# A change to a kernel

A Trainium2 kernel in Tile. Each change is traced through the code before it is run; then its result is given, and at the end why.

## The inputs

From the reference program:

~~~python
D_MODEL = 1024
BATCH = 1
SEQ = 512
DEPTH = 1
SSM_HEADS = 16
SSM_HEAD_DIM = 64
SSM_WIDTH = SSM_HEADS * SSM_HEAD_DIM
SSM_GROUPS = 2
SSM_STATE = 128
CONV_WIDTH = 4
CHUNK = 128
CONV_DIM = SSM_WIDTH + 2 * SSM_GROUPS * SSM_STATE
ATT_HEADS = 16
ATT_HEAD_DIM = 64
ATT_WIDTH = ATT_HEADS * ATT_HEAD_DIM
Q_BLOCK = 128
MIX_WIDTH = SSM_WIDTH + ATT_WIDTH
D_FF = 4 * D_MODEL
SPLITS = [SSM_WIDTH,
          SSM_WIDTH + CONV_DIM,
          SSM_WIDTH + CONV_DIM + SSM_HEADS,
          SSM_WIDTH + CONV_DIM + SSM_HEADS + ATT_WIDTH,
          SSM_WIDTH + CONV_DIM + SSM_HEADS + 2 * ATT_WIDTH,
          SSM_WIDTH + CONV_DIM + SSM_HEADS + 3 * ATT_WIDTH]
IN_COLS = SPLITS[-1] + ATT_HEADS
DEEPNORM_ALPHA = (2.0 * DEPTH) ** 0.25
DEEPNORM_BETA = (8.0 * DEPTH) ** -0.25
LN_EPS = 1e-5
RMS_EPS = 1e-5
HEAD_DIM = 64
N_Q_HEADS = 8
N_KV_HEADS = 2
Q_REP = N_Q_HEADS // N_KV_HEADS
ATTN_WIDTH = N_Q_HEADS * HEAD_DIM
KV_WIDTH = N_KV_HEADS * HEAD_DIM
WINDOW = 128
def setup_inputs(seed=0):
    out = dict(first_inputs(seed))
    for name, value in second_inputs(seed + 1).items():
        if name != "x":
            out[name + "_2"] = value
    return out
def setup_inputs(seed=0):
    import zlib
    import numpy as np
    out = dict(_drawn_inputs(seed))
    spreads = {}
    factors = {'conv_b': 6.241,
     'ln1_b': 2.981,
     'ln2_b': 3.117,
     'b_in_2': 3.012,
     'sinks_2': 50.595,
     'ln_v_g_2': 5.92,
     'ln_v_b_2': 25.869,
     'b_spatial_2': 4.199,
     'b_router_2': 3.664,
     'b_gate_2': 8.0,
     'b_up_2': 8.0,
     'b_down_2': 6.376,
     'ln2_b_2': 2.851,
     'b_out_2': 2.905}
    for name, (base, spread) in spreads.items():
        noise = np.random.default_rng([zlib.crc32(name.encode()), seed]).standard_normal(out[name].shape)
        drawn = base * np.exp(spread * noise) if base else spread * noise
        out[name] = __import__('jax').numpy.asarray(drawn.astype(out[name].dtype))
    for name, factor in factors.items():
        out[name] = (out[name] * factor).astype(out[name].dtype)
    return out
~~~

## The kernel

This version passes the check below. Parts that the changes do not touch are left out, as marked.

~~~python
import math
from contextlib import ExitStack
import numpy as np
import concourse.bass as bass
import concourse.tile as tile
from concourse import mybir
from concourse.masks import make_identity
from concourse._compat import with_exitstack
F32 = mybir.dt.float32
F32R = mybir.dt.float32r
BF16 = mybir.dt.bfloat16
I32 = mybir.dt.int32
U32 = mybir.dt.uint32
AF = mybir.ActivationFunctionType
OP = mybir.AluOpType
AX = mybir.AxisListType
PSUM = bass.MemoryType.PSUM
DRAM = bass.MemoryType.DRAM
P = 128
T = 512
D = 1024
NH = 16
ALPHA = 2.0 ** 0.25
EPS = 1e-5
NEG = -1e30
E = 32
COLS = {}
# ... lines 28 to 33 left out
NCOL = _n
class K:
    pass
def bcast_rows(ap, n):
    return ap.partition_broadcast(n)
@with_exitstack
def tile_kernel(ctx, tc, I, out, dbg=None):
    nc = tc.nc
    dve, act, pool, pe, sp = nc.vector, nc.scalar, nc.gpsimd, nc.tensor, nc.sync
    def dump(name, ap, idx=None):
        if dbg and name in dbg:
            d = dbg[name] if idx is None else dbg[name][idx]
            sp.dma_start(d, ap)
    const = ctx.enter_context(tc.tile_pool(name="const", bufs=1))
    dram = ctx.enter_context(tc.tile_pool(name="dram", bufs=1, space=DRAM))
    early = ExitStack()
    wring = early.enter_context(tc.tile_pool(name="wring", bufs=1))
    keep = early.enter_context(tc.tile_pool(name="keep", bufs=1))
    cols = const.tile([P, NCOL], F32, name="cols")
    sp.dma_start(cols, I["cols"])
    def col(name, j=0, parts=P):
        o, w = COLS[name]
        return cols[:parts, o + j:o + j + 1]
    ident = const.tile([P, P], F32, name="ident")
    make_identity(nc, ident)
    ones = const.tile([P, P], F32, name="ones")
    dve.memset(ones, 1.0)
    epsc = const.tile([P, 1], F32, name="epsc")
    dve.memset(epsc, EPS)
    iota_e = const.tile([P, E], F32, name="iota_e")
    pool.iota(iota_e, pattern=[[1, E]], base=0, channel_multiplier=0, allow_small_or_imprecise_dtypes=True)
    iota_r = const.tile([P, P], BF16, name="iota_r")
    pool.iota(iota_r, pattern=[[1, P]], base=1, channel_multiplier=0, allow_small_or_imprecise_dtypes=True)
    iota_p = const.tile([P, 1], F32, name="iota_p")
    pool.iota(iota_p, pattern=[[0, 1]], base=0, channel_multiplier=1, allow_small_or_imprecise_dtypes=True)
    strict = const.tile([P, P], BF16, name="strict")
# ... lines 70 to 72 left out
    onesb = const.tile([P, P], BF16, name="onesb")
    pool.memset(onesb, 1.0)
    mod = const.tile([P, 48], F32, name="mod")
    modp = const.tile([P, 48], F32, name="modp")
    fcol = const.tile([P, 16], F32, name="fcol")
    ysr = [keep.tile([P, T + 4], F32, name=f"ys{j}") for j in range(8)]
    ys = [t[:, 4:] for t in ysr]
    def load_w(src, shape=(8, P)):
        w = wring.tile([P, *shape], F32, name="wraw", tag="wraw", bufs=3)
        sp.dma_start(w, src)
        return w
    def split_w(w, shape=(8, P)):
        h = wring.tile([P, *shape], F32R, name="wh", tag="wh", bufs=2)
        l = wring.tile([P, *shape], F32R, name="wl", tag="wl", bufs=2)
        act.copy(h, w)
        dve.tensor_sub(l, w, h.bitcast(F32))
        return h, l
    def mm3(ps, wh, wl, xh, xl, first, last):
        pe.matmul(ps, wh, xh, start=first, stop=False)
        pe.matmul(ps, wh, xl, start=False, stop=False)
        pe.matmul(ps, wl, xh, start=False, stop=last)
    side = []
    def pump(n=1):
        for _ in range(n):
            while side:
                try:
                    next(side[0])
                    break
                except StopIteration:
                    side.pop(0)
    def drain():
        while side:
            pump()
    def chain(*gens):
        for g in gens:
            yield from g
    def mix(a_, b_, nb):
        live = [a_, b_]
        while live:
            for g, n in ((a_, 1), (b_, nb)):
                for _ in range(n):
                    if g in live:
                        try:
                            next(g)
                        except StopIteration:
                            live.remove(g)
                            continue
                        yield
    def proj(src, ps, xh, xl, rate=0, gen=None, at=()):
        wh, wl = split_w(load_w(src))
        n = len(xh)
        for k in range(n):
            mm3(ps, wh[:, k], wl[:, k], xh[k], xl[k], k == 0, k == n - 1)
            pump(rate)
            if k in at:
                next(gen, None)
    def col_sums(ps, o, acc):
        for c in range(4):
            pe.matmul(ps[:, o + c:o + c + 1], acc[:, c * P:(c + 1) * P], ones[:, :1], start=True, stop=True)
    def row_bcast(ps, cl):
        for c in range(4):
            pe.transpose(ps[:, c * P:(c + 1) * P], cl[:, c:c + 1].to_broadcast([P, P]), ident)
    def rms_rstd(pool_, bankf, acc, dst):
        ps = bankf("prms")
        col_sums(ps, 0, acc)
        c4 = pool_.tile([P, 4], F32, name="rmsc", tag="rmsc", bufs=2)
        act.activation(c4, ps[:, :4], AF.Sqrt, bias=epsc, scale=1.0 / D)
        dve.reciprocal(c4, c4)
        yield
        ps = bankf("prms")
        row_bcast(ps, c4)
        act.copy(dst, ps)
    class Norm:
        def __init__(self, pool_, bankf):
            self.pool, self.bank = pool_, bankf
            self.S = pool_.tile([P, T], F32, name="nS")
            self.Q = pool_.tile([P, T], F32, name="nQ")
            self.m0 = pool_.tile([P, T], F32, name="nm0")
        def add(self, j, r):
# ... lines 152 to 160 left out
            t = self.pool.tile([P, T], F32, name="nt", tag="nt", bufs=2)
# ... lines 162 to 164 left out
        def finish(self):
            ps = self.bank("pns")
            col_sums(ps, 0, self.S)
            col_sums(ps, 4, self.Q)
            c = self.pool.tile([P, 12], F32, name="nc")
            dve.tensor_scalar(c[:, :8], ps[:, :8], 1.0 / D, None, op0=OP.mult)
            dve.tensor_mul(c[:, 8:], c[:, :4], c[:, :4])
            dve.tensor_sub(c[:, 4:8], c[:, 4:8], c[:, 8:])
            act.activation(c[:, 4:8], c[:, 4:8], AF.Sqrt, bias=epsc)
            dve.reciprocal(c[:, 4:8], c[:, 4:8])
            dve.scalar_tensor_tensor(c[:, 8:], c[:, :4], -1.0, c[:, 4:8], op0=OP.mult, op1=OP.mult)
            self.r, self.m = self.bank("pnr"), self.bank("pnm")
            row_bcast(self.r, c[:, 4:8])
            row_bcast(self.m, c[:, 8:])
        def norm(self, r):
            dve.tensor_mul(r, r, self.r)
            dve.tensor_add(r, r, self.m)
    ph = ExitStack()
    hp_ = ph.enter_context(tc.tile_pool(name="hp", bufs=1, side="right"))
    pbc = ExitStack()
    bcp = pbc.enter_context(tc.tile_pool(name="bcp", bufs=1))
    pps = ExitStack()
    pp = pps.enter_context(tc.tile_pool(name="ps1", bufs=8, space=PSUM))
    def bank(name, parts=P):
        return pp.tile([P, T], F32, name=name, tag="bank")
    csil = const.tile([P, D], F32, name="csil", tag="csil")
    sp.dma_start(csil[:, None, :], I["c"].partition_broadcast(P))
    act.activation(csil, csil, AF.Silu)
    def ada(pool_, j):
        if pool_ is None:
            w = wring.tile([P, D], F32, name="wada", tag="wraw", bufs=3)
        else:
            w = pool_.tile([P, D], F32, name="wada", tag="wada", bufs=2)
        sp.dma_start(w, I["w_ada"][j])
        dve.scalar_tensor_tensor(w, w, 1.0, csil, op0=OP.mult, op1=OP.mult, accum_out=mod[:, j:j + 1])
        o = COLS["b_ada"][0]
        dve.tensor_add(mod[:, j:j + 1], mod[:, j:j + 1], cols[:, o + j:o + j + 1])
        dve.tensor_scalar(modp[:, j:j + 1], mod[:, j:j + 1], 1.0, None, op0=OP.add)
    hH = [hp_.tile([P, T], F32R, name=f"hH{k}") for k in range(8)]
    hL = [hp_.tile([P, T], F32R, name=f"hL{k}") for k in range(8)]
    with tc.tile_pool(name="pa0", bufs=1) as pa:
        pxs = [bank("pxs") for _ in range(8)]
        for k in range(8):
            ada(pa, 8 + k)
            ada(pa, k)
            xk = pa.tile([P, T], F32, name="xk", tag="xk", bufs=2)
# ... lines 211 to 217 left out
    upper = bcp.tile([P, P], F32, name="upper")
    dve.memset(upper, 1.0)
    pool.affine_select(upper, upper, pattern=[[1, P]], compare_op=OP.is_ge, fill=0.0, base=0, channel_multiplier=-1)
    cmask = bcp.tile([P, P], F32, name="cmask")
    dve.memset(cmask, 0.0)
    pool.affine_select(cmask, cmask, pattern=[[1, P]], compare_op=OP.is_ge, fill=NEG, base=0, channel_multiplier=-1)
    bcr = [bcp.tile([P, T + 4], F32, name=f"bc{j}") for j in range(4)]
    bc = [t[:, 4:] for t in bcr]
    sqs = keep.tile([P, T], F32, name="sqs")
    sqa = keep.tile([P, T], F32, name="sqa")
    dt = bcp.tile([P, 64], F32, name="dt")
    dt3 = dt.rearrange("p (c h) -> p c h", c=4)
    cs = bcp.tile([P, 256], F32, name="cs")
    cs3 = cs[:, :128].rearrange("p (c h) -> p c h", c=4)
    tot3 = cs[:, 128:].rearrange("p (c h) -> p c h", c=4)
    etot = bcp.tile([P, 64], F32, name="etot")
    etot3 = etot.rearrange("p (c h) -> p c h", c=4)
    dte = bcp.tile([P, 64], F32, name="dte")
    dte3 = dte.rearrange("p (c h) -> p c h", c=4)
    rowd = dram.tile([32, T], F32, name="rowd")
    zs = {}
    def add_sq(pool_, acc, y, j):
        if j == 0:
            act.square(acc, y)
        else:
            t = pool_.tile([P, T], F32, name="sqt", tag="sqt", bufs=1)
            act.square(t, y)
            pool.tensor_add(acc, acc, t)
    def zproj(j, rate):
        ps = bank("pz")
        proj(I["w_z"][j], ps, hH, hL, rate)
        zs[j] = keep.tile([P, T], F32, name="zs", tag="zs", bufs=4)
        act.activation(zs[j], ps, AF.Silu)
    pf_ctx = ExitStack()
    pf = pf_ctx.enter_context(tc.tile_pool(name="pf", bufs=1, reuse_waits="tile"))
    ND = 34
    def dt_chain(pd):
        def small(name, w=128):
            return pf.tile([P, w], F32, name=name)
        u_t = pf.tile([32, T], F32, name="u_t", tag="u_t")
# ... lines 258 to 307 left out
        rows = pf.tile([32, T], F32, name="rows", tag="u_t")
# ... lines 309 to 312 left out
    def conv(j, raw, last=False):
        t = pf.tile([P, T], F32, name="cvt", tag="cvt", bufs=2)
        dve.tensor_scalar(t, raw[:, 1:1 + T], cols[:, cvw + 4 * j:cvw + 4 * j + 1], col("conv_b", j),
                          op0=OP.mult, op1=OP.add)
        yield
        for w in range(1, 4):
            dst = raw[:, 4:] if w == 3 else t
            dve.scalar_tensor_tensor(dst, raw[:, 1 + w:1 + w + T], cols[:, cvw + 4 * j + w:cvw + 4 * j + w + 1], t,
                                     op0=OP.mult, op1=OP.add)
            yield
# ... lines 323 to 327 left out
    wsm = wring.tile([P, 8, 32], F32, name="wsm", tag="wraw", bufs=3)
    sp.dma_start(wsm, I["w_dtf"])
    wsh = wring.tile([P, 8, 32], F32R, name="wsh", tag="wh", bufs=2)
    wsl = wring.tile([P, 8, 32], F32R, name="wsl", tag="wl", bufs=2)
# ... lines 332 to 343 left out
    ya = [keep.tile([P, T], F32, name=f"ya{j}", tag=f"ya{j}") for j in range(8)]
    fox = {}
    def fox_s(j, b):
# ... lines 347 to 349 left out
        cumb = pf.tile([P, T], F32, name="cumb", tag="cumb", bufs=2)
        sp.dma_start(cumb[:, None, :], rowd[16 + h:17 + h, :].partition_broadcast(P))
        cumd = pf.tile([P, 4, P], F32, name="cumd", tag="cumd", bufs=2)
# ... lines 353 to 355 left out
        for qb in range(4):
# ... lines 357 to 361 left out
            pr = pf.tile([P, nk], F32, name=f"pr{qb}", tag=f"pr{qb}", bufs=3)
            mx = pf.tile([P, 4], F32, name="mx", tag="mx", bufs=8)
# ... lines 364 to 375 left out
    def fox_v(j, b):
# ... lines 377 to 381 left out
        def tr(kb):
            n = T - kb * P
            ps = bank("ppt")
            for qb in range(kb, 4):
                pe.transpose(ps[:, (qb - kb) * P:(qb - kb + 1) * P], prs[qb][:, kb * P:(kb + 1) * P], ident)
            ph_ = pf.tile([P, n], F32R, name=f"pH{kb}", tag=f"pH{kb}", bufs=1)
            pl_ = pf.tile([P, n], F32R, name=f"pL{kb}", tag=f"pL{kb}", bufs=1)
            act.copy(ph_, ps[:, :n])
            dve.tensor_sub(pl_, ps[:, :n], ph_.bitcast(F32))
            pts[kb] = (ph_, pl_)
        def pv(kb):
            pe.matmul(yp[:, kb * P:], vt[:, kb, b, :], pts[kb][0], start=kb == 0, stop=False, skip_group_check=True)
            pe.matmul(yp[:64, kb * P:], vt[:, kb, b, :64], pts[kb][1], start=False, stop=kb == 3,
                      skip_group_check=True)
# ... lines 396 to 403 left out
        t = pf.tile([64, T], F32, name="yt", tag="yt", bufs=2)
# ... lines 405 to 409 left out
    def qkv(j, rate):
# ... lines 411 to 413 left out
        vf = pf.tile([P, T], F32, name="vf", tag="vf", bufs=1)
# ... lines 415 to 418 left out
        qA = [pf.tile([P, T], F32R, name=f"qA{b}", tag=f"qA{b}", bufs=2) for b in range(2)]
        kA = [pf.tile([P, T], F32R, name=f"kA{b}", tag=f"kA{b}", bufs=2) for b in range(2)]
        kL = pf.tile([P, T], F32R, name="kL", tag="kL", bufs=2)
        vt = pf.tile([P, 4, 2, P], F32R, name="vt", tag="vt", bufs=3)
# ... lines 423 to 460 left out
    px = px_ctx.enter_context(tc.tile_pool(name="px", bufs=1, reuse_waits="tile"))
    yaH = [px.tile([P, T], F32R, name=f"yaH{k}") for k in range(8)]
    yaL = [px.tile([P, T], F32R, name=f"yaL{k}") for k in range(8)]
    xc = [px.tile([P, D], F32, name=f"xc{c}") for c in range(4)]
    st = [px.tile([P, D], F32, name=f"st{c}") for c in range(3)]
    cbt = [px.tile([P, 4, P], F32, name=f"cbt{g}") for g in range(2)]
    def ssm_prep():
# ... lines 468 to 474 left out
        btok = [px.tile([P, 4, P], F32, name=f"btok{g}", tag=f"dec{g}") for g in range(2)]
# ... lines 476 to 488 left out
        def h8(ap):
            return ap.rearrange("p (h d) -> p h d", h=8)
        for c in range(4):
            xes = []
            for hf in range(2):
# ... lines 494 to 500 left out
                if c < 3:
                    xe = px.tile([P, 512], F32, name="xe", tag="csb", bufs=4)
# ... lines 503 to 516 left out
    def ssm_pair(j):
        g = j // 4
        work = []
        for b in range(2):
            h = 2 * j + b
            csb = px.tile([P, T], F32, name="csb", tag="csb", bufs=4)
            sp.dma_start(csb[:, None, :], rowd[h:h + 1, :].partition_broadcast(P))
            dec = px.tile([P, 4, P], F32, name="dec", tag=f"dec{b}", bufs=1)
# ... lines 525 to 550 left out
    def split_ya():
        for i in range(8):
            w = col("att_w", i)
            act.mul(yaH[i], ya[i], w)
            dve.scalar_tensor_tensor(yaL[i], ya[i], w, yaH[i].bitcast(F32), op0=OP.mult, op1=OP.subtract)
            dump("ya", ya[i], i)
            yield
# ... lines 558 to 563 left out
    pr2 = ctx.enter_context(tc.tile_pool(name="pr2", bufs=1, side="right", reuse_waits="tile"))
    def big(name, i):
        return pr2.tile([P, D], F32, name=name, tag=f"big{i}")
# ... lines 567 to 577 left out
    t2 = [t2b[i // 2][:, (i % 2) * T:(i % 2 + 1) * T] for i in range(8)]
# ... lines 579 to 586 left out
    pn = pn_ctx.enter_context(tc.tile_pool(name="pn", bufs=1, reuse_waits="tile"))
    n1 = Norm(pn, bank)
    with tc.tile_pool(name="p2", bufs=1, reuse_waits="tile") as p2:
        rss = p2.tile([P, T], F32, name="rss")
        ysH = [p2.tile([P, T], F32R, name=f"ysH{k}") for k in range(8)]
        ysL = [p2.tile([P, T], F32R, name=f"ysL{k}") for k in range(8)]
# ... lines 593 to 597 left out
        for ob in range(8):
            xa = p2.tile([P, T], F32, name="xa", tag="xa", bufs=2)
# ... lines 600 to 616 left out
    pff = pff_ctx.enter_context(tc.tile_pool(name="pff", bufs=1, reuse_waits="tile"))
    ff = ya + ys + [pff.tile([P, T], F32, name=f"ff{f}") for f in range(16)]
    def relu2(f, ps):
        act.activation(ff[f], ps, AF.Relu)
        act.square(ff[f], ff[f])
    with tc.tile_pool(name="pfi", bufs=1, reuse_waits="tile") as pfi:
        h2H = [pfi.tile([P, T], F32R, name=f"h2H{k}") for k in range(8)]
        h2L = [pfi.tile([P, T], F32R, name=f"h2L{k}") for k in range(8)]
        pb8 = [bank("pff") for _ in range(6)]
        for k in range(8):
            n1.norm(x1[k])
            act.activation(h2H[k], x1[k], AF.Identity, bias=fcol[:, 8 + k:9 + k], scale=fcol[:, k:k + 1])
            t = pfi.tile([P, T], F32, name="h2t", tag="h2t", bufs=2)
# ... lines 630 to 646 left out
    with tc.tile_pool(name="pfo", bufs=1, reuse_waits="tile") as pfo:
        def ff_k(k):
            fh = pfo.tile([P, T], F32R, name="fh", tag="fh", bufs=5)
            fl = pfo.tile([P, T], F32R, name="fl", tag="fl", bufs=5)
            act.copy(fh, ff[k])
            dve.tensor_sub(fl, ff[k], fh.bitcast(F32))
            return fh, fl
        def ff_end(j, ps):
            t = pfo.tile([P, T], F32, name="xa1", tag="xa1", bufs=2)
            act.mul(t, x1[j], ALPHA)
            dve.scalar_tensor_tensor(x1[j], ps, modp[:, 40 + j:41 + j], t, op0=OP.mult, op1=OP.add)
            n2.add(j, x1[j])
# ... lines 659 to 680 left out
    sb = pm_ctx.enter_context(tc.tile_pool(name="p4", bufs=1, reuse_waits="tile"))
    pin_ctx = ExitStack()
    pin = pin_ctx.enter_context(tc.tile_pool(name="pin", bufs=1, reuse_waits="tile"))
    m2 = sb.tile([P, 2, 2 * P], F32, name="m2")
# ... lines 685 to 689 left out
    snk = sb.tile([P, 8], F32, name="snk")
    sp.dma_start(snk[:, None, :], I["sinks"].partition_broadcast(P))
    wr = pr2.tile([P, 8, E], F32, name="wr")
    brow = pr2.tile([P, E], F32, name="brow")
# ... lines 694 to 696 left out
    for i in range(2):
        ln12.append(pr2.tile([P, D], F32, name="ln12", tag="wada", bufs=2))
        sp.dma_start(ln12[i][:, None, :], I["ln12"][i:i + 1].partition_broadcast(P))
    iota_pt = pr2.tile([P, 1], F32, name="iota_pt")
    dve.tensor_scalar(iota_pt, iota_p, float(T), None, op0=OP.add)
    tv = pr2.tile([P, 4, E, 6], BF16, name="tv")
# ... lines 703 to 706 left out
    selr = pr2.tile([P, E], F32R, name="selr")
    ident4 = ident.rearrange("p (a e) -> p a e", a=4)
    selt = sb.tile([P, 2, E], F32, name="selt")
    dve.tensor_add(selt, ident4[:, :2], ident4[:, 2:])
    dve.tensor_add(selr, selt[:, 0], selt[:, 1])
    b0 = wring.tile([P, D], F32, name="b0", tag="wraw", bufs=3)
    bgu = const.tile([P, D], F32R, name="bgu", tag="csil")
# ... lines 714 to 720 left out
    lnv = sb.tile([P, 2, 512], F32, name="lnv")
    sp.dma_start(lnv.rearrange("p a b -> p (a b)")[:, None, :], I["lnv"].partition_broadcast(P))
    wsp = sb.tile([P, 8, P], F32, name="wsp")
# ... lines 724 to 726 left out
    bsp = sb.tile([P, 4, P], F32, name="bsp")
    sp.dma_start(bsp, I["b_sp"])
    bq = sb.tile([P, 4], F32, name="bq")
    o2 = COLS["b_in2"][0]
    dve.tensor_scalar(bq, cols[:, o2:o2 + 4], 0.125, None, op0=OP.mult)
    x2H = [pin.tile([P, T], F32R, name=f"x2H{k}") for k in range(8)]
    x2L = [pin.tile([P, T], F32R, name=f"x2L{k}") for k in range(8)]
# ... lines 734 to 744 left out
    kd = [sb.tile([P, T], F32, name=f"kd{i}") for i in range(2)]
    sg_ = [sb.tile([P, T], F32, name=f"sg{k}") for k in range(4)]
    vt2 = sb.tile([P, 4, P], F32, name="vt2")
    gel = [sb.tile([P, T], F32, name="gf", tag="gf", bufs=4) for _ in range(4)]
    qt2, ug = ya[:4], ya[4:]
    mixH = {}
    mixL = [keep.tile([P, T], F32R, name=f"mixL{i}", tag="zs", bufs=4) for i in range(4)]
    for i in (2, 3):
        t = pr2.tile([P, D], F32R, name=f"mixL{2 * i}", tag=f"big{i}")
        mixL += [t[:, :T], t[:, T:]]
    def mix_h(j):
        mixH[j] = keep.tile([P, T], F32R, name=f"mixH{j}", tag=f"ya{j}")
        return mixH[j]
# ... lines 758 to 761 left out
    vf = pin.tile([P, T], F32, name="vf2", tag="pr2", bufs=3)
# ... lines 763 to 767 left out
    def v_tok():
        ps = bank("pvt2")
        for c in range(4):
            pe.transpose(ps[:, c * P:(c + 1) * P], vf[:, c * P:(c + 1) * P], ident)
        dve.tensor_copy(vt2, ps.rearrange("p (c n) -> p c n", c=4))
        yield
    def att_s(j, b, n0, box):
# ... lines 775 to 777 left out
        pr = pin.tile([P, 2, 2 * P], F32, name="pr2", tag="pr2", bufs=3)
# ... lines 779 to 785 left out
        s_ = pin.tile([P, 8], F32, name="st2", tag="st2", bufs=4)
# ... lines 787 to 802 left out
    def att_v(j, b, n0, box, yp):
# ... lines 804 to 809 left out
        pt = pin.tile([P, 4, P], F32, name="pt2", tag="pt2", bufs=2)
# ... lines 811 to 821 left out
        box, yps = [], {}
# ... lines 823 to 835 left out
    def gate_j(j):
# ... lines 837 to 840 left out
        gx = pin.tile([P, 8, 64], F32, name="gx", tag="gx", bufs=2)
        gq = pin.tile([P, 8, 64], F32, name="gq", tag="gq", bufs=1)
        gs = pin.tile([P, 2, 8], F32, name="gs", tag="gs", bufs=2)
# ... lines 844 to 888 left out
    NR1, NR = 11, 14
    er1 = ctx.enter_context(tc.tile_pool(name="er1", bufs=1, side="right", reuse_waits="tile"))
    sm = ctx.enter_context(tc.tile_pool(name="t2s", bufs=1, side="right", reuse_waits="tile"))
    raws = []
    PRE, PS = 4, 18
    def raw_order():
        def mat(name, e):
            for kk in range(4):
                yield name, e, kk
        for i in range(E + 1):
            if i < E:
                yield from mat("w_gate", i)
                yield from mat("w_up", i)
            if i > 0:
                yield from mat("w_down", i - 1)
    regs = {}
    raw_it = raw_order()
    ring = list(range(NR))
    def raw_tile():
        ring.append(ring.pop(0))
        return (er1 if ring[-1] < NR1 else sb).tile([P, 2, D], F32, name="eraw", tag=f"eraw{ring[-1]}")
    def raw_dma(raw, name, e, kk, late=False):
        last = e == E - 1
        if e >= PRE:
# ... lines 913 to 915 left out
        src = I[name][bass.ds(e, 1), kk * 256:(kk + 1) * 256, :]
        src = src.rearrange("a (k p) f -> p (a k) f", p=P)
# ... lines 918 to 924 left out
    def top_up(n, late=False):
        while len(raws) < n:
            item = next(raw_it, None)
            if item is None:
                return
            raw = raw_tile()
            raw_dma(raw, *item, late)
            raws.append(raw)
    hd = dram.tile([T, D], F32, name="hd")
    accd = dram.tile([T + P, D], F32, name="accd")
    pso = [[bank("po2") for hf in range(2)] for c in range(4)]
    def out2_res(c):
        for hf in range(2):
            for k in range(4):
                pe.matmul(pso[c][hf][:, k * P:(k + 1) * P], x2[4 * hf + k][:, c * P:(c + 1) * P], ident,
                          start=False, stop=False, skip_group_check=True)
    def out2(k, c, w):
        tk = slice(c * P, (c + 1) * P)
        for hf in range(2):
            s_ = slice(hf * 512, (hf + 1) * 512)
            for i, (a_, b_) in enumerate(((mixH, w[0]), (mixL, w[0]), (mixH, w[1]))):
                pe.matmul(pso[c][hf], a_[k][:, tk], b_[:, s_], start=k == 0 and i == 0, stop=k == 7 and i == 2,
                          skip_group_check=True)
# ... lines 948 to 958 left out
    def out2_end(c):
        for k in (6, 7):
            out2(k, c, wo[k])
    NV = 6
    top = sm.tile([P, 4, 8], F32, name="top")
    tix = sm.tile([P, 4, 8], U32, name="tix")
    tif = sm.tile([P, 4, 4], F32, name="tif")
    lg = sm.tile([P, 4, E], F32, name="lg")
    oh = sm.tile([P, 16, E], BF16, name="oh")
    sel = sm.tile([P, 4, E], F32, name="sel")
    selb = sm.tile([P, 4, E], BF16, name="selb")
    posm = sm.tile([P, 4, E], F32, name="posm")
    gates = sm.tile([P, 4, E], F32, name="gates")
    cnt = sm.tile([P, E], F32, name="cnt")
    ht = [None] * 4
    mvs = [sm.tile([P, 3], F32, name=f"mv{c}") for c in range(4)]
    def ln3_stats(c):
        bs = sm.tile([P, 2, 6], F32, name="bs", tag="bs", bufs=2)
        mv = mvs[c]
        for hf in range(2):
            dve.bn_stats(bs[:, hf], pso[c][hf])
        dve.bn_aggr(mv[:, :2], bs)
        act.activation(mv[:, 1:2], mv[:, 1:2], AF.Sqrt, bias=epsc)
        dve.reciprocal(mv[:, 1:2], mv[:, 1:2])
        dve.scalar_tensor_tensor(mv[:, 2:3], mv[:, 0:1], -1.0, mv[:, 1:2], op0=OP.mult, op1=OP.mult)
# ... lines 984 to 998 left out
    def route(c):
        hTc = sm.tile([P, 8, P], F32, name="hTc", tag="up" if c % 2 else "gt")
        for q in range(2):
            ps = bank("pht")
            for k in range(4):
                kk = 4 * q + k
                pe.transpose(ps[:, k * P:(k + 1) * P], ht[c][:, kk * P:(kk + 1) * P], ident)
            act.copy(hTc[:, 4 * q:4 * q + 4], ps.rearrange("p (k n) -> p k n", k=4))
        ps = bank("plg")
# ... lines 1008 to 1027 left out
    sb = ctx.enter_context(tc.tile_pool(name="t2", bufs=1, reuse_waits="tile"))
# ... lines 1029 to 1045 left out
    pg = ctx.enter_context(tc.tile_pool(name="t2ps", bufs=1, space=PSUM, reuse_waits="tile"))
    idxg = sb.tile([P, E + 1], I32, name="idxg")
    idxs = sb.tile([P, E + 1], I32, name="idxs")
    gsl = sb.tile([P, E + 1], F32, name="gsl")
    def slot_tok(ps, n, ig, is_):
        pv = sb.tile([P, n, 3], F32, name="pvi", tag=f"pvi{n}", bufs=2)
        t = sb.tile([P, 3, n], F32, name="tmpi", tag=f"tmpi{n}", bufs=2)
        dve.tensor_copy(pv, ps)
        dve.tensor_add(t[:, 0], pv[:, :, 0], pv[:, :, 1])
        dve.tensor_copy(ig, t[:, 0])
        dve.tensor_scalar(t[:, 2], pv[:, :, 2], -1.0, 1.0, op0=OP.mult, op1=OP.add)
        dve.scalar_tensor_tensor(is_, t[:, 2], iota_pt, t[:, 0], op0=OP.mult, op1=OP.add)
    def slot_gate(ps, n, gc):
        pv = sb.tile([P, n, 3], F32, name="pvg", tag=f"pvg{n}", bufs=2)
        dve.tensor_copy(pv, ps)
        dve.tensor_add(gc, pv[:, :, 0], pv[:, :, 1])
        dve.tensor_add(gc, gc, pv[:, :, 2])
    def onehot(at):
        oh = sb.tile([P, 4, P], BF16, name="ohr", tag="ohr", bufs=2)
        for c in range(4):
            dve.tensor_scalar(oh[:, c], iota_r, at[:, c:c + 1], None, op0=OP.is_equal)
        return oh
    def idx_group(g0, n, at=None, to=None):
        ps = pg.tile([P, n, NV], F32, name="pidx", tag="pt", bufs=1)
        for e in range(g0, g0 + n):
            oh = onehot((posm if e < PRE else posP)[:, :, e] if at is None else at)
            for c in range(4):
                pe.matmul(ps[:, e - g0], oh[:, c], tv[:, c, e], start=c == 0, stop=c == 3)
        sl = slice(g0, g0 + n) if to is None else slice(to, to + 1)
        slot_tok(ps[:, :, 0:3], n, idxg[:, sl], idxs[:, sl])
        slot_gate(ps[:, :, 3:6], n, gsl[:, sl])
    posP = sb.tile([P, 4, E], F32, name="posP")
    selP = sb.tile([P, E], F32R, name="selP")
    permi = sb.tile([P, E], I32, name="permi")
    mx = sb.tile([P, E], F32, name="mx")
    def split_gates(lo, hi, src):
        d_ = sm.tile([P, 4, E], F32, name="gd3", tag="up")[:, :, lo:hi]
        for q in range(3):
            src_ = src[:, :, lo:hi] if q == 0 else d_
            dve.tensor_copy(tv[:, :, lo:hi, 3 + q], src_)
            if q < 2:
                dve.tensor_sub(d_, src_, tv[:, :, lo:hi, 3 + q])
    def exchange():
        w = sm.tile([P, 16, E], F32, name="xw", tag="gt")
        perm, keep, xe, t, gatP = w[:, 0], w[:, 1], w[:, 2], w[:, 4:8], w[:, 8:12]
        dve.tensor_scalar(perm, cnt, float(P), -1024.0, op0=OP.is_gt, op1=OP.mult)
        dve.tensor_add(perm, perm, iota_e)
        dve.tensor_reduce(xe[:, 0:1], perm[:, PRE:], axis=AX.X, op=OP.min)
        dve.tensor_scalar(xe[:, 1:2], xe[:, 0:1], 0.0, None, op0=OP.is_lt)
        dve.scalar_tensor_tensor(xe[:, 0:1], xe[:, 0:1], 1024.0 - PS, xe[:, 1:2], op0=OP.add, op1=OP.mult)
# ... lines 1096 to 1103 left out
        mb, kb = (m_[:, None, :].to_broadcast([P, 4, E]) for m_ in (mx, keep))
        for src, dst in ((posm, posP), (gates, gatP)):
            dve.tensor_mul(t, src, mb)
            dve.tensor_reduce(xe[:, 4:8], t, axis=AX.X, op=OP.add)
            dve.tensor_mul(t, src[:, :, PS:PS + 1].to_broadcast([P, 4, E]), mb)
            dve.tensor_mul(dst, src, kb)
            dve.tensor_add(dst, dst, t)
            dve.tensor_copy(dst[:, :, PS], xe[:, 4:8])
        split_gates(PRE, E, gatP)
    ns = [0]
    def split_k(raw_k):
        h = sb.tile([P, D], F32R, name="eh", tag="eh", bufs=4)
        l = sb.tile([P, D], F32R, name="el", tag="el", bufs=4)
        act.copy(h, raw_k)
        (pool if ns[0] < 4 else dve).tensor_sub(l, raw_k, h.bitcast(F32))
        ns[0] += 1
        return h, l
    want, cap, lent = [0], [NR], []
    def ring_slot(i, shape, dtype=F32):
        return (er1 if i < NR1 else sb).tile(shape, dtype, name="lent", tag=f"eraw{i}")
    def give_back(i):
        ring.insert(0, i)
        cap[0] += 1
    def ring_k(k):
        if k % 2 == 0:
            box["raw"] = raws.pop(0)
        yield box["raw"][:, k % 2]
        if k % 2:
            if want[0]:
                want[0] -= 1
                cap[0] -= 1
                lent.append(ring.pop(0))
            top_up(cap[0])
    def slow_k(name, er):
        def get(k):
            raw = big("rawk", k % 2)
            sp.dma_start(raw[:, None, :], I[name][bass.ds(er, 1), k * P:(k + 1) * P, :].rearrange("a p f -> p a f"))
            yield raw
        return get
    def expert_mm(xs, pss, bias=None, sel_=None, mid=None, get=ring_k):
        if bias is not None:
            r = slice(64 * bias, 64 * bias + 64)
            for ps in pss:
                for hf in range(2):
                    pe.matmul(ps[:, hf], sel_[r].to_broadcast([64, P]), bgu[r, hf * 512:(hf + 1) * 512],
                              start=True, stop=False)
        for k in range(8):
            for go in (mid or {}).get(k, ()):
                go()
            for raw in get(k):
                h, l = split_k(raw)
            for (xh, xl), ps in zip(xs, pss):
                for hf in range(2):
                    s_ = slice(hf * 512, (hf + 1) * 512)
                    pe.matmul(ps[:, hf], xh[:, k], h[:, s_], start=k == 0 and bias is None, stop=False)
                    pe.matmul(ps[:, hf], xl[:, k], h[:, s_], start=False, stop=False)
                    pe.matmul(ps[:, hf], xh[:, k], l[:, s_], start=False, stop=k == 7)
    places = {"AH": (sb, "AH"), "AL": (sb, "AL"), "BH": (pr2, "big2"), "BL": (pr2, "big3")}
    def operand(name):
        pool_, tag = places[name]
        return pool_.tile([P, 8, P], F32R, name=name, tag=tag)
    def transposed(src, tag, scale=1.0, cuts=1):
        ps = pg.tile([P, 8, P], F32, name="pt_", tag="pt", bufs=1)
        h, l = [operand(tag + n) for n in "HL"] if isinstance(tag, str) else tag
        n = 8 // cuts
        for q in range(cuts):
            ks = slice(q * n, (q + 1) * n)
            for k in range(q * n, (q + 1) * n):
                pe.transpose(ps[:, k], src[:, k * P:(k + 1) * P], ident)
            act.mul(h[:, ks], ps[:, ks], scale)
            dve.scalar_tensor_tensor(l[:, ks], ps[:, ks], scale, h[:, ks].bitcast(F32), op0=OP.mult, op1=OP.subtract)
        return h, l
    def xgather(gi, xg):
        pool.indirect_dma_start(out=xg, out_offset=None, in_=hd[:, :],
                                in_offset=bass.IndirectOffsetOnAxis(ap=gi, axis=0))
    def xg_of(e):
        xg = pr2.tile([P, D], F32, name="xg", tag="wada", bufs=2)
        xgather(idxg[:, e:e + 1], xg)
        return xg
    def psum2(tag):
        return pg.tile([P, 2, 512], F32, name="ps_" + tag, tag=tag, bufs=1)
    def epi_gate(pG, g=None):
        g = sm.tile([P, D], F32, name="gt", tag="gt") if g is None else g
        dve.tensor_scalar(g, pG.rearrange("p a b -> p (a b)"), 7.0, None, op0=OP.min)
        act.activation(g, g, AF.Silu, scale=1.702)
        return g
    def epi_up(pU, g, u_=None):
        u_ = sm.tile([P, D], F32, name="up", tag="up") if u_ is None else u_
        dve.tensor_scalar(u_, pU.rearrange("p a b -> p (a b)"), 7.0, -7.0, op0=OP.min, op1=OP.max)
        dve.scalar_tensor_tensor(u_, u_, 1.0, g, op0=OP.add, op1=OP.mult)
        return u_
    ny = [0]
    def finish(pD, gcol, si, y=None):
        if y is None:
            y = big("yo", ny[0] % 2)
            ny[0] += 1
        act.mul(y, pD.rearrange("p a b -> p (a b)"), gcol)
        pool.indirect_dma_start(out=accd[:, :], out_offset=bass.IndirectOffsetOnAxis(ap=si, axis=0),
                                in_=y, in_offset=None, compute_op=OP.add)
    NI = 16
    def table():
        NB = 3 * E
        fl = sb.tile([P, NB], F32, name="fl")
# ... lines 1207 to 1210 left out
        pa = sb.tile([P, NB], F32, name="pfa")
        dve.tensor_copy(pa, fl)
        d_ = 1
        while d_ < NB:
            pb = sb.tile([P, NB], F32, name="pfb", tag="pfb", bufs=2)
            dve.tensor_copy(pb[:, :d_], pa[:, :d_])
            dve.tensor_add(pb[:, d_:], pa[:, d_:], pa[:, :NB - d_])
            pa = pb
            d_ *= 2
        niv = sb.tile([P, 1], I32, name="niv")
        dve.tensor_copy(niv, pa[:, NB - 1:NB])
        rk = sb.tile([P, NB], F32, name="rk")
        dve.tensor_mul(rk, pa, fl)
        it16 = sb.tile([P, NI], F32, name="it16")
        pool.iota(it16, pattern=[[1, NI]], base=1, channel_multiplier=0, allow_small_or_imprecise_dtypes=True)
        codes = sb.tile([P, 2, NB], F32, name="codes")
        pool.iota(codes[:, 0], pattern=[[0, 3], [1, E]], base=0, channel_multiplier=0, allow_small_or_imprecise_dtypes=True)
        pool.iota(codes[:, 1], pattern=[[P, 3], [0, E]], base=P, channel_multiplier=0, allow_small_or_imprecise_dtypes=True)
        tbl = sb.tile([P, 2, NI], F32, name="tbl")
        NQ = 8
        for q0 in range(0, NI, NQ):
            mt = sm.tile([P, NQ, NB], F32, name="mt", tag="gt")
            dve.tensor_tensor(mt, it16[:, q0:q0 + NQ].unsqueeze(2).to_broadcast([P, NQ, NB]),
                              rk[:, None, :].to_broadcast([P, NQ, NB]), op=OP.is_equal)
            for q in range(2):
                m_ = sm.tile([P, NQ, NB], F32, name="mt2", tag="up")
                dve.tensor_mul(m_, mt, codes[:, q:q + 1].to_broadcast([P, NQ, NB]))
                dve.tensor_reduce(tbl[:, q, q0:q0 + NQ], m_, axis=AX.X, op=OP.add)
        tbi = sb.tile([P, NI], I32, name="tbi")
        dve.tensor_copy(tbi, tbl[:, 0])
        return tbl, tbi, niv
    rowe = sb.tile([P, 1], F32, name="rowe")
    for q in range(4):
        pool.iota(rowe[q * E:(q + 1) * E], pattern=[[0, 1]], base=0, channel_multiplier=1,
                  allow_small_or_imprecise_dtypes=True)
    def prepare(cl, ig, is_, gc, se):
        eb = sb.tile([P, 2], F32, name="eb")
        dve.tensor_copy(eb, tbl[:, :, cl].rearrange("p a b -> p (a b)"))
        me = sb.tile([P, E], F32, name="me")
        dve.tensor_scalar(me, iota_e, eb[:, 0:1], None, op0=OP.is_equal)
        pe4 = sb.tile([P, 2, 4], F32, name="pe4")
        for q, src in enumerate((posm, gates)):
            m_ = sb.tile([P, 4, E], F32, name="mpe")
            dve.tensor_mul(m_, src, me[:, None, :].to_broadcast([P, 4, E]))
            dve.tensor_reduce(pe4[:, q], m_, axis=AX.X, op=OP.add)
        dve.tensor_scalar(pe4[:, 0], pe4[:, 0], eb[:, 1:2], None, op0=OP.subtract)
        tw = sb.tile([P, 4, NV], BF16, name="tw")
        dve.tensor_copy(tw[:, :, 0:3], tv[:, :, 0, 0:3])
        gd = sb.tile([P, 4], F32, name="gd")
# ... lines 1260 to 1265 left out
        ps = pg.tile([P, NV], F32, name="pidx2", tag="pt", bufs=1)
# ... lines 1267 to 1271 left out
    ixB = sb.tile([P, 2], I32, name="ixB")
    gcB = sb.tile([P, 1], F32, name="gcB")
    seB = sb.tile([P, 1], F32R, name="seB")
    def block(er, cl):
        prepare(cl, ixB[:, 0:1], ixB[:, 1:2], gcB, seB)
        xg = sm.tile([P, D], F32, name="xgB", tag="gt")
        xgather(ixB[:, 0:1], xg)
        x = transposed(xg, "A")
        pG = psum2("G")
        expert_mm([x], [pG], 0, seB, get=slow_k("w_gate", er))
        gs_ = epi_gate(pG)
        pU = psum2("U")
        expert_mm([x], [pU], 1, seB, get=slow_k("w_up", er))
        hid = epi_up(pU, gs_)
        h = transposed(hid, "B", 1.0 / 1.702)
        pD = psum2("D")
        expert_mm([h], [pD], get=slow_k("w_down", er))
        finish(pD, gcB, ixB[:, 1:2], sm.tile([P, D], F32, name="yB", tag="gt"))
    box = {}
    psg_ = pg.tile([P, 2, 2, 3], F32, name="pidx", tag="pt", bufs=1)
    ohs = [onehot(posm[:, :, e]) for e in range(2)]
# ... lines 1293 to 1296 left out
    xg_ = xg_of(0)
    box["xg"] = xg_of(1)
    for c in range(5):
        tc.keep_in_program_order(pool.dma_start(accd[c * P:(c + 1) * P, :], ht[c % 4]))
    top_up(NR, late=True)
    gx_ = sb.tile([P, 4, 4], F32, name="gx_")
    gsum = sb.tile([P, 4], F32, name="gsum")
# ... lines 1304 to 1309 left out
    ohg = sm.tile([P, 16, E], F32, name="ohg", tag="gt")
# ... lines 1311 to 1313 left out
    psg_ = pg.tile([P, 2, 3], F32, name="pidx", tag="D", bufs=1)
# ... lines 1315 to 1317 left out
    slot_gate(psg_, 2, gsl[:, 0:2])
    box["x"] = transposed(xg_, "A", cuts=4)
    top_up(NR)
    def next_x(e, tag):
        def go():
            box["x"] = transposed(box["xg"], tag)
            if e + 2 < E:
                box["xg"] = xg_of(e + 2)
        return go
    def next_h(u_, tag):
        def go():
            box["h"] = transposed(u_, tag, 1.0 / 1.702)
        return go
    def two_gather():
        box["C"] = ring_slot(lent[0], [P, 2, 8, P], F32R)
        box["W"] = ring_slot(lent[1], [P, 2, D])
        xgather(idxg[:, E:], box["W"][:, 0])
    def two_x():
        box["x2"] = transposed(box["W"][:, 0], (box["C"][:, 0], box["C"][:, 1]))
    def two_h():
        box["h2"] = transposed(box["W"][:, 1], (box["C"][:, 0], box["C"][:, 1]), 1.0 / 1.702)
        give_back(lent[1])
    gT = sb.tile([3 * E, T], F32R, name="gT")
    u_ = None
    for e in range(E):
        x, two = [box["x"]], e == PS
        pG = [psum2("G")]
        if two:
            x.append(box["x2"])
            pG.append(psum2("U"))
        if e == PS - 4:
            at = sb.tile([P, 4], F32, name="at2")
# ... lines 1350 to 1359 left out
        sel_ = (selr if e < PRE else selP)[:, e:e + 1]
        expert_mm(x, pG, 0, sel_, mid)
        if e == 0:
            idx_group(2, 2)
# ... lines 1364 to 1366 left out
        elif e == 24:
            tbl, tbi, niv = table()
        elif e == 24 + 1:
            ps = pg.tile([P, 512], F32, name="pgT", tag="pt", bufs=1)
            g3 = sm.tile([P, 4, 3, E], F32, name="g3", tag="gt")
# ... lines 1372 to 1379 left out
        elif e == E - 2:
            b0, bdn, lnr = (ring_slot(lent.pop(), sh, d_) for sh, d_ in
                            (([3 * E, D], F32), ([3 * E, D], F32R), ([P, 2, D], F32)))
            for q in range(3):
# ... lines 1384 to 1387 left out
            for i in range(2):
                sp.dma_start(lnr[:, i:i + 1, :], I["ln22"][i:i + 1].partition_broadcast(P))
        gs_ = [epi_gate(pG[0])]
        if two:
            gs_.append(epi_gate(pG[1], box["W"][:, 0]))
        pU = [psum2("G"), psum2("U")] if two else [psum2("U")]
        expert_mm(x, pU, 1, sel_, None if e else {4: [next_x(0, "B")]})
        nu = epi_up(pU[0], gs_[0])
        if two:
            epi_up(pU[1], gs_[1], box["W"][:, 1])
        if e:
            h, pD = [box["h"]], [psum2("D")]
            if e == PS + 1:
                h.append(box["h2"])
                pD.append(psum2("G"))
            mid = {4: [next_x(e, "B")]} if e + 1 < E else {5: [next_h(nu, "B")]}
            if e == PS - 1:
                mid[6] = [two_x]
            expert_mm(h, pD, mid=mid)
            finish(pD[0], gsl[:, e - 1:e], idxs[:, e - 1:e])
            if e == PS + 1:
                finish(pD[1], gsl[:, E:], idxs[:, E:])
                give_back(lent[0])
        u_ = nu
    pD = psum2("D")
    expert_mm([box["h"]], [pD])
    def ring_tile(shape, dtype=F32):
        ring.append(ring.pop(0))
        return ring_slot(ring[-1], shape, dtype)
    gcol = gsl[:, E - 1:E]
    tokf = sb.tile([P, 1], F32, name="tokf")
    dve.tensor_copy(tokf, idxs[:, E - 1:E])
    iot = sm.tile([P, T], F32, name="iot", tag="gt")
    pool.iota(iot, pattern=[[1, T]], base=0, channel_multiplier=0, allow_small_or_imprecise_dtypes=True)
    S = ring_tile([P, T], F32R)
    dve.tensor_scalar(S, iot, tokf, None, op0=OP.is_equal)
    rs = [ring_tile([P, D]) for c in range(4)]
    yh, yl = [ring_tile([P, 2, 512], F32R) for i in range(2)]
    for hf in range(2):
        act.mul(yh[:, hf], pD[:, hf], gcol)
        dve.scalar_tensor_tensor(yl[:, hf], pD[:, hf], gcol, yh[:, hf].bitcast(F32), op0=OP.mult, op1=OP.subtract)
    epsa = sb.tile([P, 1], F32, name="epsa")
    dve.memset(epsa, EPS / ALPHA ** 2)
    def last_norm():
        for c in range(4):
            sp.dma_start(rs[c], accd[c * P:(c + 1) * P, :])
        for c in range(4):
            tk = slice(c * P, (c + 1) * P)
            ps = psum2(("G", "U", "pt", "D")[c])
            for hf in range(2):
                s_ = slice(hf * 512, (hf + 1) * 512)
                pe.matmul(ps[:, hf], gT[:, tk], bdn[:, s_], start=True, stop=False)
                pe.matmul(ps[:, hf], ident, rs[c][:, s_], start=False, stop=False)
                pe.matmul(ps[:, hf], S[:, tk], yh[:, hf], start=False, stop=False)
                pe.matmul(ps[:, hf], S[:, tk], yl[:, hf], start=False, stop=True)
            bs = sm.tile([P, 2, 6], F32, name="bs", tag="bs", bufs=2)
            mv = mvs[c]
            for hf in range(2):
                dve.bn_stats(bs[:, hf], ps[:, hf])
            dve.bn_aggr(mv[:, :2], bs)
            act.activation(mv[:, 1:2], mv[:, 1:2], AF.Sqrt, bias=epsa)
            dve.reciprocal(mv[:, 1:2], mv[:, 1:2])
            dve.scalar_tensor_tensor(mv[:, 2:3], mv[:, 0:1], -1.0, mv[:, 1:2], op0=OP.mult, op1=OP.mult)
            for hf in range(2):
                s_ = slice(hf * 512, (hf + 1) * 512)
                r = rs[c][:, s_]
                act.activation(r, ps[:, hf], AF.Identity, bias=mv[:, 2:3], scale=mv[:, 1:2])
                dve.tensor_mul(r, r, lnr[:, 0, s_])
                (pool if c < 3 else dve).tensor_add(r, r, lnr[:, 1, s_])
                if c == 3:
                    sp.dma_start(out[0, tk, s_], r)
            if c < 3:
                sp.dma_start(out[0, tk, :], rs[c])
    last_norm()
    n_items = nc.values_load(niv[0:1, 0:1], min_val=0, max_val=NI)
    with tc.For_i(0, n_items, 1) as it:
        er = sp.value_load(tbi[0:1, bass.ds(it, 1)], min_val=0, max_val=E - 1)
        block(er, bass.ds(it, 1))
        last_norm()
def host(inputs):
    A = {k: np.asarray(v) for k, v in inputs.items()}
# ... lines 1469 to 1475 left out
    def blocks(w, kc=8):
        return c(w.reshape(kc, P, -1, P).transpose(2, 1, 0, 3))
# ... lines 1478 to 1501 left out
    r["w_router"] = c(A["w_router_2"][0].reshape(8, P, E).transpose(1, 0, 2))
    for n in ("w_gate", "w_up", "w_down", "b_gate", "b_up", "b_down"):
        r[n] = c(A[n + "_2"][0])
    r["ln12"] = c(np.stack([A["ln1_g_2"], A["ln1_b_2"]], 0))
# ... lines 1506 to 1508 left out
    def put(name, arr):
        o, w = COLS[name]
        pc[:, o:o + w] = arr
    def fcol(v):
        return v.reshape(-1, P).T
# ... lines 1514 to 1531 left out
def kernel(**inputs):
    import concourse.bacc as _bacc
    from concourse.bass_utils import run_bass_kernel_spmd as _run
    nc = _bacc.Bacc("TRN2", target_bir_lowering=False, num_devices=1)
    arrays, args = {}, {}
    for name, a in host(inputs).items():
        arrays[f"in_{name}_dram"] = a
        args[name] = nc.dram_tensor(f"in_{name}_dram", a.shape, mybir.dt.from_np(a.dtype), kind="ExternalInput").ap()
    out = nc.dram_tensor("out_0_dram", (1, T, D), F32, kind="ExternalOutput").ap()
    with tile.TileContext(nc) as tc:
        tile_kernel(tc, args, out)
    r = _run(nc, [arrays], core_ids=[0])
    return r.results[0]["out_0_dram"]
~~~

## The check

Each version is built for the chip and then run in the instruction-level simulator with its race detector on. The run must end, and the outputs must be finite and agree with the reference within bounds. A version can fail by a data race, a semaphore race, a deadlock, NaN or inf, wrong values, a read of memory that it has not written, or a refusal by the build. The simulator fills memory that was never written with NaN and refuses most reads of bytes that still belong to an earlier tile. Tile gives a tile its slot at its first write; tiles of one tag take their slots in the order in which the code first writes them, while other ready work may be reordered; a deadlock over slots is found when the kernel is built. The race detector takes semaphore waits and drains, with what follows from them, as order. Queue order serves between TensorE's matmuls and transposes, except in the row-tile case below; on another engine it does not order a compute instruction's write after an earlier compute instruction's read, whatever the distance. It also counts as data races, when nothing orders them, two engines on one PSUM bank and 32-partition quadrant, reads included; two matmuls from different row tiles of one tiling mode into one bank and quadrant; and two Pool instructions in which different Q7 cores both read or both write the same 16 partitions, the cores being counted from each operand's start partition. A wait on an engine's compute instruction covers its earlier compute instructions. Most reads of SBUF or PSUM bytes last written under another tensor's name are refused, padding included.

## Change 1, to the kernel above

~~~diff
--- before.py
+++ after.py
@@ -1121,6 +1121,9 @@
     want, cap, lent = [0], [NR], []
     def ring_slot(i, shape, dtype=F32):
         return (er1 if i < NR1 else sb).tile(shape, dtype, name="lent", tag=f"eraw{i}")
+    def ring_tile(shape, dtype=F32):
+        ring.append(ring.pop(0))
+        return ring_slot(ring[-1], shape, dtype)
     def give_back(i):
         ring.insert(0, i)
         cap[0] += 1
@@ -1134,11 +1137,21 @@
                 cap[0] -= 1
                 lent.append(ring.pop(0))
             top_up(cap[0])
-    def slow_k(name, er):
+    def loop_k(name, er):
+        box["raw"] = []
+        def load():
+            raw = ring_tile([P, 2, D])
+            kk = box["n"]
+            box["n"] += 1
+            src = I[name][bass.ds(er, 1), kk * 256:(kk + 1) * 256, :]
+            sp.dma_start(raw, src.rearrange("a (k p) f -> p (a k) f", p=P))
+            box["raw"].append(raw)
         def get(k):
-            raw = big("rawk", k % 2)
-            sp.dma_start(raw[:, None, :], I[name][bass.ds(er, 1), k * P:(k + 1) * P, :].rearrange("a p f -> p a f"))
-            yield raw
+            if k == 0:
+                box["n"] = 0
+            if k % 2 == 0:
+                load()
+            yield box["raw"][-1][:, k % 2]
         return get
     def expert_mm(xs, pss, bias=None, sel_=None, mid=None, get=ring_k):
         if bias is not None:
@@ -1217,8 +1230,9 @@
             dve.tensor_add(pb[:, d_:], pa[:, d_:], pa[:, :NB - d_])
             pa = pb
             d_ *= 2
-        niv = sb.tile([P, 1], I32, name="niv")
-        dve.tensor_copy(niv, pa[:, NB - 1:NB])
+        niv = sb.tile([P, 2], I32, name="niv")
+        dve.tensor_copy(niv[:, 0:1], pa[:, NB - 1:NB])
+        dve.tensor_scalar(niv[:, 1:2], pa[:, NB - 1:NB], 1.0, None, op0=OP.min)
         rk = sb.tile([P, NB], F32, name="rk")
         dve.tensor_mul(rk, pa, fl)
         it16 = sb.tile([P, NI], F32, name="it16")
@@ -1278,14 +1292,14 @@
         xgather(ixB[:, 0:1], xg)
         x = transposed(xg, "A")
         pG = psum2("G")
-        expert_mm([x], [pG], 0, seB, get=slow_k("w_gate", er))
+        expert_mm([x], [pG], 0, seB, get=loop_k("w_gate", er))
         gs_ = epi_gate(pG)
         pU = psum2("U")
-        expert_mm([x], [pU], 1, seB, get=slow_k("w_up", er))
+        expert_mm([x], [pU], 1, seB, get=loop_k("w_up", er))
         hid = epi_up(pU, gs_)
         h = transposed(hid, "B", 1.0 / 1.702)
         pD = psum2("D")
-        expert_mm([h], [pD], get=slow_k("w_down", er))
+        expert_mm([h], [pD], get=loop_k("w_down", er))
         finish(pD, gcB, ixB[:, 1:2], sm.tile([P, D], F32, name="yB", tag="gt"))
     box = {}
     psg_ = pg.tile([P, 2, 2, 3], F32, name="pidx", tag="pt", bufs=1)
@@ -1411,9 +1425,6 @@
         u_ = nu
     pD = psum2("D")
     expert_mm([box["h"]], [pD])
-    def ring_tile(shape, dtype=F32):
-        ring.append(ring.pop(0))
-        return ring_slot(ring[-1], shape, dtype)
     gcol = gsl[:, E - 1:E]
     tokf = sb.tile([P, 1], F32, name="tokf")
     dve.tensor_copy(tokf, idxs[:, E - 1:E])
@@ -1460,9 +1471,12 @@
                 sp.dma_start(out[0, tk, :], rs[c])
     last_norm()
     n_items = nc.values_load(niv[0:1, 0:1], min_val=0, max_val=NI)
+    n_any = nc.values_load(niv[0:1, 1:2], min_val=0, max_val=1)
+    ring[:] = ring[:NR - 8]
     with tc.For_i(0, n_items, 1) as it:
         er = sp.value_load(tbi[0:1, bass.ds(it, 1)], min_val=0, max_val=E - 1)
         block(er, bass.ds(it, 1))
+    with tc.For_i(0, n_any, 1) as it:
         last_norm()
 def host(inputs):
     A = {k: np.asarray(v) for k, v in inputs.items()}
~~~

### Trace

1. The diff, hunk by hunk.
   - `ring_tile` moves up beside `ring_slot`. Its body is the same: rotate `ring`, then make a tile with tag `eraw{ring[-1]}`.
   - `slow_k` becomes `loop_k`. `big("rawk", k % 2)` (tags big0 and big1, [P, D]) becomes `ring_tile([P, 2, D])` on the eraw tags, with one load per two k. It keeps state in `box["raw"]` and `box["n"]`.
   - `niv` grows from [P, 1] to [P, 2] I32; column 1 is min(count, 1).
   - `block` calls `loop_k` three times.
   - The old `ring_tile` definition goes.
   - At the tail: `n_any`, `ring[:] = ring[:NR - 8]`, and `last_norm()` moves from the item loop into a second `For_i` of 0 or 1 trips.

2. Is the moved `ring_tile` bound to the right list? It closes over `ring` and `ring_slot`, both defined above it in the same function, and `ring[:] =` alters the list in place. Each trace-time call therefore sees the current ring, and the tail's own calls (`S`, `rs`, `yh`, `yl`) resolve to it. This closes.

3. Does `loop_k` load the right rows? For `w_gate`, k = 0 sets n = 0 and loads kk = 0 (rows 0 to 255); k = 1 yields `[:, 1]` of that tile. k = 2 loads rows 256 to 511, and k = 6 loads kk = 3, rows 768 to 1023. The rearrange `a (k p) f -> p (a k) f` gives [128, 2, 1024], the shape of the tile, and half j holds rows kk*256 + j*128 + p. That is k*P + p, what `slow_k` loaded. `box["raw"] = []` runs when each `loop_k` is built, between two `expert_mm` calls, so the list is empty when `w_up` starts. The values are right.

4. Are the `niv` columns written before they are read? `dve.tensor_copy(niv[:, 0:1], ...)` and `dve.tensor_scalar(niv[:, 1:2], ..., 1.0, None, op0=OP.min)` write both columns on all partitions. The operands are SBUF, F32 in and I32 out, as the copy already had. Counts up to 16 are exact in the Vector engine's FP32. `values_load(niv[0:1, 1:2])` reads a written word. With zero items n_any = 0 and the first `last_norm` stands; with one or more items n_any = 1. The growth of 4 bytes needs no sum.

5. Does moving `last_norm` change the final values? Each `block` adds into `accd` through `finish`. The norm after all items reads the complete `accd`, and the DRAM dependence between the accumulate and `sp.dma_start(rs[c], accd[...])` is tracked by Tile. Its other operands include `gT`, `bdn`, `lnr`, `S`, `yh`, `yl` and `rs`. They must all still hold their data in the second loop, so their tiles stay live across the whole first loop. That makes the slots of the ring the next question.

6. Which ring slots are free at `ring[:] = ring[:NR - 8]`? The list starts as `list(range(NR))`, 14 entries. `ring_k` removes an entry with `lent.append(ring.pop(0))`. The two of `two_gather` come back through `give_back(lent[1])` in `two_h` and `give_back(lent[0])` at e = PS + 1. At e = E - 2, `b0, bdn, lnr` take three entries by `lent.pop()`, and no printed line gives these back. On the printed lines the ring then has 14 - 3 = 11 entries.

7. Could the unseen lines leave more? The lines setting `want`, and those after the three `ring_slot` calls, are left out. But `bdn` and `lnr` are read in `last_norm`, while after e = E - 2's gate the raw tiles for `up` 30, `down` 29, expert 31 and `down` 30 are still to be consumed and topped up around the ring. A ring holding those two slots would hand them to later raw tiles, and the version before the change passes. So at most 12 entries remain even if `b0`'s slot came back.

8. The seven tail tiles, by hand, with 11 entries named r0..r10 before the tail. `S` rotates r0 to the end and takes it; `rs[0..3]` take r1..r4; `yh` and `yl` take r5 and r6. The ring is now [r7, r8, r9, r10, r0, r1, r2, r3, r4, r5, r6]. Free entries: the first 4. `NR - 8` is 14 - 8 = 6, so `ring[:6]` is [r7, r8, r9, r10, r0, r1]. The fifth is the slot of `S` and the sixth that of `rs[0]`. With 12 entries the first 5 are free and the sixth is `S`. In either case a live tile's slot stays in the shortened ring.

9. Do the loads reach that slot? `block` is traced once, with 3 `loop_k` of 4 loads each: 12 `ring_tile` calls over 6 entries. Gate takes r7, r8, r9, r10. Up's first load (kk = 0) takes r0, up's second takes r1, its third and fourth r7 and r8. Down takes r9, r10, r0, r1. So the fifth load asks for a tile of tag `eraw{r0}`, whose single slot (the pool has `bufs=1`) is held by `S`.

10. What happens at that load? Under Tile the new tile gets its slot at its first write, the `sp.dma_start(raw, ...)`, and that must come after the release of `S`, which depends on all its accessors. Is the last reader of `S` before the loop? No: `last_norm()` in `with tc.For_i(0, n_any, 1)` reads `pe.matmul(ps[:, hf], S[:, tk], yh[:, hf], ...)`, and that is traced after the first loop ends. The load lies inside the first loop, which must finish before the second begins. The load waits for `S`'s release, the release waits for the second loop, and the second loop waits for the load's loop. That is a cycle on slots. It depends on no runtime count, since both loops are built regardless of `n_items`.

11. Would it instead be a silent overwrite, giving wrong values? The tiles are distinct objects on one tag, so slot allocation is Tile's, and it does not hand out a slot with unreleased accessors. The finding stays a cycle.

12. The remaining places, briefly. Without the overlap, slot reuse inside the block closes: r7's gate tile has its last reads in `split_k` (ACT copy, then a subtraction on Pool or DVE), all traced before up's third load takes that slot again. The removed `big("rawk")` leaves big0 and big1 to `yo` and the earlier users, and nothing reads `rawk` any more. PSUM tags G, U, D and pt in the second loop are taken after `block`'s readers. `sp.value_load` of `er` is unchanged, and the weight loads stay on sp with it. These add no fault.

13. Weighing: the one fault is the ring cut to six entries where at most five, and four by the printed lines, are free. It is met when the kernel is built, on every schedule, ahead of any simulated instruction. The forecast is a slot deadlock found by the build, at up's first or second load in `block`.

Verdict before the run: it deadlocks (chance of passing: 5 in 100).

### Result

The version deadlocked.

~~~text
DeadlockException: Deadlock detected!
Tile lent_20424 (needed by I-20246, BassTileLoopBlock from kernel.py::1476) is waiting for a slot of tag 'eraw12' of pool 't2' (bufs=1); all of that tag's slots are held by lent_20107.
If the tiles on a line above must be live at the same time, raise bufs= for their tag or give some of them another tag.
  line 1555, in kernel: with tile.TileContext(nc) as tc:
~~~

## Trying a fix

Steps 8 to 10 found it. Tile lent_20424, needed by loop block I-20246 at line 1476, waits for eraw12 in t2, held by lent_20107, likely S. The shortened ring must exclude all seven tail tiles, however many entries were lent before.

~~~diff
--- before.py
+++ after.py
@@ -1473,5 +1473,5 @@
     n_items = nc.values_load(niv[0:1, 0:1], min_val=0, max_val=NI)
     n_any = nc.values_load(niv[0:1, 1:2], min_val=0, max_val=1)
-    ring[:] = ring[:NR - 8]
+    ring[:] = ring[:len(ring) - 7]
     with tc.For_i(0, n_items, 1) as it:
         er = sp.value_load(tbi[0:1, bass.ds(it, 1)], min_val=0, max_val=E - 1)
~~~

Each of the seven `ring_tile` calls moves its entry to the back, so dropping seven entries leaves only free slots: four of 11, or five of 12. Twelve loads rotate over those slots, and their readers are traced before reuse, so the slot cycle goes. No tag or byte is added. The remaining risk is a fault in the two new loops that the build stopped short of, or a left-out line that puts a live slot back into the ring. Chance of passing: 88 in 100.

The patched version passed the check.

The patched version passed, on the simulator and not on a chip, so the build now places both loops. The patch cures the fault and keeps every part of the change; it gives up one or two of the six load slots. The first try's "likely S" rests on left-out lines and stays unproven, and its "four of 11, or five of 12" was not told apart by the run.

## Why change 1 failed

The rule comes from the message: a tag with `bufs=1` cannot serve two tiles that must both be live. A tile written before a loop and used in a later loop keeps its slot through the loop before it, so none of the slots of the seven tail tiles may be lent to `block`.

Before the change, `slow_k` loaded into `big("rawk", k % 2)` and took no ring slot.

On a chip. The build stops while the instructions are being ordered, so no program exists and nothing reaches a chip.

The trace in hindsight. One clause of the trace is false: step 5 says that `rs` must hold its data into the second loop, but `last_norm` loads `rs` afresh there with `sp.dma_start(rs[c], accd[c * P:(c + 1) * P, :])`. Only its tile, and so its slot, stays in use, and the step's conclusion stands. Steps 6 and 8 to 10 decided it. Steps 6 and 7 rested partly on left-out lines, which is why they allowed 11 or 12 entries. The patched version subtracts from `len(ring)`, so it fits both counts and its pass does not settle which holds. The failing run does settle that Tile reports the overlap as a build deadlock rather than overwriting silently, the doubt in step 11. Whether it is the fifth or the sixth load that takes the tile waited for stays open, since the message names the loop block as what waits and does not name the load.

To carry over. When a loop body is given slots from a ring that earlier tiles also use, set apart the entries lent out and those whose tiles were written before the loop and are still used in it or after it. The slice handed to the loop must hold none of them; a count is enough only where, as here, the free entries stand together at the front of the list.
